# A change to a kernel

A Trainium2 kernel in raw Bass. Each change is traced through the code before it is run; then its result is given, and at the end why.

## The inputs

From the reference program:

~~~python
D_MODEL = 1024
BATCH = 1
SEQ = 256
DEPTH = 2
HEAD_DIM = 64
ATT_HEADS = D_MODEL // HEAD_DIM
ATT_WIDTH = ATT_HEADS * HEAD_DIM
ROT_DIM = HEAD_DIM // 4
ROPE_THETA = 500000.0
DILATED_PATTERNS = ((128, 1), (512, 4), (2048, 16))
MAX_REACH = 2048
Q_BLOCK = 128
SSM_WIDTH = D_MODEL // 2
SSM_GROUP = 16
SSM_GROUPS = SSM_WIDTH // SSM_GROUP
SSM_STATE = 64
POOL_WIDTH = 2 * D_MODEL
POOL_WINDOWS = (2, 4, 8, 16)
POOL_GROUP = POOL_WIDTH // len(POOL_WINDOWS)
EVEN_IN = 4 * ATT_WIDTH + 2 * SSM_WIDTH
EVEN_OUT = ATT_WIDTH + SSM_WIDTH
ODD_IN = 2 * POOL_WIDTH
N_EVEN = (DEPTH + 1) // 2
N_ODD = DEPTH // 2
RMS_EPS = 1e-6
RET_HEAD_DIM = 128
RET_WIDTH = D_MODEL // 2
RET_HEADS = RET_WIDTH // RET_HEAD_DIM
HGRN_HEAD_DIM = 128
HGRN_WIDTH = D_MODEL - RET_WIDTH
HGRN_HEADS = HGRN_WIDTH // HGRN_HEAD_DIM
MIX_WIDTH = RET_WIDTH + HGRN_WIDTH
IN_WIDTHS = [RET_WIDTH] * 4 + [HGRN_WIDTH] * 5
IN_COLS = sum(IN_WIDTHS)
RET_CHUNK = 128
HGRN_CHUNK = 64
ROPE_BASE = 10000.0
def setup_inputs(seed=0):
    out = dict(first_inputs(seed))
    for name, value in second_inputs(seed + 1).items():
        if name != "x":
            out[name + "_2"] = value
    return out
def setup_inputs(seed=0):
    import zlib
    import numpy as np
    out = dict(_drawn_inputs(seed))
    spreads = {}
    factors = {'ssm_a_re': 8.0,
     'ssm_glu_b': 5.917,
     'norm1_g_2': 2.822,
     'ret_norm_g_2': 6.363,
     'hgrn_norm_g_2': 6.573,
     'lower_bounds_2': 8.0,
     'norm2_g_2': 4.292,
     'final_norm_g_2': 2.832}
    for name, (base, spread) in spreads.items():
        noise = np.random.default_rng([zlib.crc32(name.encode()), seed]).standard_normal(out[name].shape)
        drawn = base * np.exp(spread * noise) if base else spread * noise
        out[name] = __import__('jax').numpy.asarray(drawn.astype(out[name].dtype))
    for name, factor in factors.items():
        out[name] = (out[name] * factor).astype(out[name].dtype)
    return out
~~~

## The kernel

This version passes the check below. Parts that the changes do not touch are left out, as marked.

~~~python
from contextlib import ExitStack
import math
import numpy as np
import concourse.bass as bass
from concourse import mybir
F32 = mybir.dt.float32
F32R = mybir.dt.float32r
U8 = mybir.dt.uint8
ALU = mybir.AluOpType
ACT = mybir.ActivationFunctionType
X = mybir.AxisListType.X
P = 128
S = 256
D = 1024
NT = S // P
DC = D // P
HEADS, HD = 16, 64
# ... lines 18 to 23 stand in the diff
LEVELS = 8
NE, CAP, FF = 16, 32, 1024
EPS = 1e-6
# ... lines 27 to 32 left out
ROUND = 12582912.0
TURN = 6.283185
VEC = {}
# ... lines 36 to 49 stand in the diff
NCON = _at
def constants():
    con = np.zeros((P, NCON), np.float32)
    put = lambda name, a: con.__setitem__((slice(None), slice(*CON[name])), np.asarray(a, np.float32).reshape(P, -1))
    put("ident", np.eye(P))
    i, j = np.arange(S)[:, None], np.arange(S)[None, :]
    d = i - j
    mult = (d <= 128).astype(float) + ((d % 4 == 0) & (d <= 512)) + ((d % 16 == 0) & (d <= 2048))
    logm = np.where((d >= 0) & (mult > 0), np.log(np.maximum(mult, 1)), MASKED)
    put("attmask", np.concatenate([logm[:P, :P], logm[P:, :]], 1))
    pos = np.arange(S, dtype=np.float32)
    inv = (np.float32(500000.0) ** (-np.arange(0, ROT, 2, dtype=np.float32) / ROT)).astype(np.float32)
    ang = pos[:, None] * inv[None, :]
# ... lines 63 to 69 stand in the diff
    put("rot_s", tok(np.sin(ang)))
    put("quarter", np.full((P, 1), 0.25))
    put("round", np.full((P, 1), ROUND))
    put("unround", np.full((P, 1), -ROUND))
    put("slots", np.broadcast_to(np.arange(1, CAP + 1), (P, CAP)))
# ... lines 75 to 82 left out
    decay = dec.reshape(RH, NT, P, S).transpose(2, 0, 1, 3).astype(np.float32)
    a, b = np.arange(P)[:, None], np.arange(P)[None, :]
    masks = np.zeros((P, LEVELS, P), np.float32)
    masks[:, 0] = a == b
    for l in range(1, LEVELS):
# ... lines 88 to 94 stand in the diff
        self.eng, self.sem, self.n = eng, sem, 0
    def go(self, ins):
        self.n += 1
        ins.then_inc(self.sem, 1)
    def settle(self):
        self.eng.wait_ge(self.sem, self.n)
    def link(self, ins):
        self.go(ins)
        self.settle()
def build(nc, a, out):
    with ExitStack() as ctx:
        def sb(name, shape, dt=F32):
            return ctx.enter_context(nc.sbuf_tensor(name, shape, dt))
        def sem(name):
            return ctx.enter_context(nc.semaphore(name))
        WORK = 17920
        shared = [("ring", [P, RING, SLOT]), ("xs", [P, NT, D]), ("xT", [P, DC, S]), ("work", [P, WORK])]
        with ExitStack() as names:
            ring, xs, xT, work = [names.enter_context(nc.sbuf_tensor(n, shape, F32)) for n, shape in shared]
        ring_r, xs_r, xT_r, work_r = [sb(n + "_parts", shape, F32R) for n, shape in shared]
        x = sb("x", [P, NT, D])
        row = sb("row", [P, D])
# ... lines 117 to 121 left out
        DP = [ctx.enter_context(nc.psum_tensor(f"dense{i}", [P, 2, 512], F32)) for i in range(2)]
        WB = [ctx.enter_context(nc.psum_tensor(f"bank{i}", [P, 512], F32)) for i in range(4)]
        def vc(name, c=None):
            lo, hi = VEC[name]
            return vec[:, lo:hi] if c is None else vec[:, lo + c:lo + c + 1]
        def cn(name):
            lo, hi = CON[name]
            return con[:, lo:hi]
        ident = cn("ident")
        def area(at, pattern, **sizes):
            n = 1
            for v in sizes.values():
                n *= v
            assert at + n <= WORK, (at, n)
            return work[:, at:at + n].rearrange(pattern, **sizes)
        q_tok = area(0, "p (i n) -> p i n", i=NT, n=D)
        k_tok = area(2048, "p (i n) -> p i n", i=NT, n=D)
        v_tok = area(4096, "p (i n) -> p i n", i=NT, n=D)
        gaT = area(6144, "p (c s) -> p c s", c=8, s=S)
        uT = area(8192, "p (c s) -> p c s", c=4, s=S)
        gsT = area(9216, "p (c s) -> p c s", c=4, s=S)
# ... lines 143 to 162 stand in the diff
        sg = area(16896, "p (c s) -> p c s", c=4, s=S)
        esc = [area(14336 + 384 * b, "p (k n) -> p k n", k=3, n=P) for b in range(2)]
        escT = [area(15104 + 384 * b, "p (k n) -> p k n", k=3, n=P) for b in range(2)]
# ... lines 166 to 223 left out
        zeros = area(5504, "p (n) -> p n", n=P)
        stat = sb("stat", [P, 8, 8])
# ... lines 226 to 257 left out
        unit_done = sem("unit_done")
# ... lines 259 to 271 left out
        PIECES = 8
# ... lines 273 to 280 left out
        def slot_of(u, parts=None):
            _, k, n = units[u]
# ... lines 283 to 299 left out
        bmat_in = sem("bmat_in")
        cmat_in = sem("cmat_in")
        pool_in = sem("pool_in")
        row_in = sem("row_in")
        act_own, dve_own, pool_own = sem("act_own"), sem("dve_own"), sem("pool_own")
# ... lines 305 to 310 left out
        dense_out = sem("dense_out")
        eps_set = sem("eps_set")
        gated = sem("gated")
        pv_done = sem("pv_done")
# ... lines 315 to 328 stand in the diff
        tiny_v = sem("tiny_v")
        qk_ps = sem("qk_ps")
        qk_sb = sem("qk_sb")
# ... lines 332 to 390 left out
        def _(sp):
# ... lines 392 to 402 left out
            for l in range(2):
# ... lines 404 to 407 left out
                def load_moe(e, j, turn=None):
# ... lines 409 to 416 left out
                    else:
                        sp.wait_ge(unit_done, free_at(place[u]))
# ... lines 419 to 435 left out
            sp.dma_start(out.rearrange("(i p) n -> p i n", p=P), xs[:]).then_inc(out_sent, 16)
            sp.wait_ge(out_sent, 16)
        @block.gpsimd
        def _(gp):
# ... lines 440 to 462 stand in the diff
                for i in range(NT):
                    x1, x2 = hv[:, i, :, 0:8], hv[:, i, :, 8:16]
                    cc = cn("rope_c").rearrange("p (i c) -> p i c", i=NT)[:, i:i + 1, :].to_broadcast([P, HEADS, 8])
                    ss = cn("rope_s").rearrange("p (i c) -> p i c", i=NT)[:, i:i + 1, :].to_broadcast([P, HEADS, 8])
                    t4 = [rtmp[:, n * P:(n + 1) * P].rearrange("p (h c) -> p h c", c=8) for n in range(4)]
# ... lines 468 to 471 left out
                    g.tensor_tensor(x1, t4[0], t4[1], ALU.subtract).then_inc(rope_done, 1)
                    g.tensor_tensor(x2, t4[2], t4[3], ALU.add).then_inc(rope_done, 1)
                    gp.wait_ge(rope_done, 4 * w + 2 * i + 2)
            def low_part(u):
                hi, lo = slot_of(u, True)
                full = slot_of(u)
                nk, half = units[u][1], units[u][1] * units[u][2] // PIECES
                pieces = [(k, slice(n, n + half)) for k in range(nk) for n in range(0, units[u][2], half)]
                if u in POOL_HIGH:
                    gp.wait_ge(landed[slot_no[u]], 16 * count_in[u])
                    gp.wait_ge(unit_done, free_at(high_place[u]))
# ... lines 483 to 485 left out
                else:
                    gp.wait_ge(hi_done, SCALAR_HIGH.index(u) + 1)
                for k, n in pieces:
                    g.tensor_tensor(lo[:, k, n], full[:, k, n], hi[:, k, n].bitcast(F32),
                                    ALU.subtract).then_inc(pool_lo_done, 1)
            low_part(9)
            gp.wait_ge(x_hi_done, 1)
            g.tensor_tensor(x0_lo, xT[:].rearrange("p c (i s) -> p c i s", i=NT),
# ... lines 494 to 499 stand in the diff
            low_part(12)
            gp.wait_ge(pv_done, HEADS)
            gp.dma_start(poolm, a["pool_mat"].rearrange("p (w n) -> p w n", w=4)).then_inc(pool_in, 16)
            low_part(13)
            gp.wait_ge(x_ready, 2)
            gp.dma_start(row[:], a["post_norm"][1:2, :].partition_broadcast(P)).then_inc(row_in, 16)
            gp.wait_ge(x_ready, 4)
            n_rot = 0
            for l in range(2):
                for w, t in enumerate((rq_tok, rk_tok)):
                    gp.wait_ge(dense_out, 26 + 11 * l + 7 + w)
                    hv = t.rearrange("p i (h c) -> p i h c", c=RD)
                    for i in range(NT):
# ... lines 513 to 520 left out
                        g.tensor_tensor(x1, t4[0], t4[1], ALU.subtract).then_inc(rot_done, 1)
                        g.tensor_tensor(x2, t4[2], t4[3], ALU.add).then_inc(rot_done, 1)
# ... lines 523 to 535 left out
        def _(act):
# ... lines 537 to 557 left out
            def tok_out(u, dst, lo, scale=1.0, d=None):
                act.wait_ge(unit_done, u + 1)
                s.activation(dst[:, :, lo:lo + 512], DP[u % 2 if d is None else d][:], ACT.Copy, scale=scale).then_inc(dense_out, 1)
            def t_out(u, dst, c0, func=ACT.Copy, d=None):
                act.wait_ge(unit_done, u + 1)
                s.activation(dst[:, c0:c0 + 4, :], DP[u % 2 if d is None else d][:].rearrange("p b (c s) -> p (b c) s", c=2),
                             func).then_inc(dense_out, 1)
# ... lines 565 to 570 left out
            s.activation(small[:, 1, :], vc("log_dt"), ACT.Exp).then_inc(tiny, 1)
            act.wait_ge(tiny, 1)
            s.activation(small[:, 2, :], small[:, 1, :], ACT.Ln).then_inc(tiny, 1)
            act.wait_ge(tiny_v, 1)
            s.activation(small[:, 5, :], small[:, 4, :], ACT.Exp).then_inc(tiny, 1)
            act.wait_ge(tiny, 3)
# ... lines 577 to 587 stand in the diff
                             bias=nmax[:, h, 0:1], accum_out=esum[:, h, 0:1]).then_inc(sc_exp, 1)
                s.activation(esc[h % 2][:, 1:3, :], esc[h % 2][:, 1:3, :], ACT.Exp, scale=-1.0,
                             bias=nmax[:, h, 1:2], accum_out=esum[:, h, 1:2]).then_inc(sc_exp, 1)
            def high_part(u):
                act.wait_ge(landed[place[u] % RING], 16 * count_in[u])
# ... lines 593 to 615 stand in the diff
                s.activation(dst, WB[b % 4][:].rearrange("p (c s) -> p c s", c=2), ACT.Copy).then_inc(qk_sb, 1)
            s.activation(x0_hi, xT[:], ACT.Copy).then_inc(x_hi_done, 1)
            t_out(7, gsT, 0, ACT.Silu)
            for h in range(HEAD_STEPS[8][-1] - 1):
                exps(h)
            act.wait_ge(unit_done, 9)
            for c in range(4):
                s.activation(sg[:, c, :], DP[0][:, c // 2, (c % 2) * S:(c % 2 + 1) * S], ACT.Sigmoid,
                             bias=vc("glu_b", c)).then_inc(dense_out, 1)
# ... lines 625 to 656 left out
            for l in range(2):
# ... lines 658 to 669 left out
                def mixed_keys(n):
                    half = 1 << (n - 1)
# ... lines 672 to 733 left out
        def _(dve):
            own = Chain(dve, dve_own)
            v = nc.vector
            tt, ts, stt = v.tensor_tensor, v.tensor_scalar, v.scalar_tensor_tensor
# ... lines 738 to 777 left out
            def sm(n):
                return small[:, n, :]
            dve.wait_ge(tiny, 2)
            own.link(tt(sm(3), vc("log_dt"), sm(2), ALU.subtract))
            own.link(stt(sm(3), sm(3), 1.0, sm(1), ALU.add, ALU.mult))
            tt(sm(4), vc("a_re"), sm(3), ALU.mult).then_inc(tiny_v, 1)
# ... lines 784 to 789 left out
            ts(sm(0), sm(12), 1.0 / (2 * math.pi), None, ALU.mult).then_inc(phi_ready, 1)
# ... lines 791 to 795 left out
            own.link(tt(sm(8), sm(8), sm(10), ALU.subtract))
            tt(sm(9), sm(0), sm(11), ALU.subtract).then_inc(tiny_v, 1)
            dve.wait_ge(tiny, 4)
            own.link(tt(sm(6), sm(4), sm(6), ALU.subtract))
# ... lines 800 to 866 stand in the diff
                for i in range(NT):
                    src = WB[3][:].rearrange("p (h i n) -> p i h n", h=4, i=NT)[:, i]
                    rec = erec[:, 4 * hb:4 * hb + 4, i:i + 1].to_broadcast([P, 4, HD])
# ... lines 870 to 872 left out
            for h in range(HEADS + 1):
                if h < HEADS:
# ... lines 875 to 877 left out
                    v.tensor_tensor_reduce(esc[h % 2][:, 0, :], WB[h % 2][:, 0:P], am[:, 0:P], -1.0, -MASKED,
                                           ALU.add, ALU.min, nmax[:, h, 0:1]).then_inc(sc_max, 1)
# ... lines 880 to 895 left out
            for b in range(4):
                dve.wait_ge(at_ps, b + 1)
                both = slice(2 * b, 2 * b + 2)
# ... lines 899 to 938 left out
            for l in range(2):
# ... lines 940 to 942 left out
                flat = lambda t: t.rearrange("p h s -> p (h s)")
# ... lines 944 to 970 left out
                def operands(n):
                    half = 1 << (n - 2)
                    nb = RH * S // (2 * half)
                    M, D0 = 2 * nb, DEC_AT[n - 2]
                    both = [[RH * S + half, 2], [2 * half, nb], [1, half]]
                    return (view(Q2_AT, both), view(D0 + 1, [[M - 1, 2], [2, nb], [0, half]]),
                            view(K2_AT, both), view(D0 + M + 1, [[-(M + 1), 2], [2, nb], [0, half]]))
                def lengthen_keys(n):
                    if n <= LEVELS:
                        _, _, kv, by = operands(n)
# ... lines 981 to 986 left out
                for n in range(2, LEVELS + 1):
                    dve.wait_ge(lv_ps, 9 * l + n)
                    dve.wait_ge(lv_ready, LV * l + 2 * n)
                    qv, by, _, _ = operands(n)
# ... lines 991 to 1017 left out
                def merge(k):
                    gain, gate = ((f"ret_{l}", rgT), (f"hgrn_{l}", hgT))[k]
                    for b in range(2):
                        dve.wait_ge(gm_ps, 4 * l + 2 * (1 - k) + b + 1)
                        both = slice(4 * k + 2 * b, 4 * k + 2 * b + 2)
# ... lines 1023 to 1118 left out
        def _(pe):
            mm, tr = nc.tensor.matmul, nc.tensor.transpose
# ... lines 1121 to 1165 left out
            def rows_unit(u, act_T, first, last_unit, slots=()):
# ... lines 1167 to 1181 left out
                last.then_inc(unit_done, 1)
            count = {"xs": 0, "xT": 0}
            def transpose_x(i):
                count["xs"] += 1
                pe.wait_ge(xs_ready, count["xs"])
# ... lines 1187 to 1198 left out
                tile_in_xT()
            pe.wait_ge(small_in, 32)
            for i in range(NT):
# ... lines 1202 to 1235 stand in the diff
                    for i in range(NT):
                        ch = 2 * (b % 4) + c
                        last = tr(WB[b % 4][:, (2 * c + i) * P:(2 * c + i + 1) * P], src[:, i, ch * P:(ch + 1) * P], ident)
                last.then_inc(qk_ps, 1)
            def head_step(h):
                if h == 0:
                    pe.wait_ge(qk_sb, 8)
                if h < HEADS:
# ... lines 1244 to 1247 left out
                    mm(WB[h % 2][:, P:3 * P], qT[r, c, P:S], kT[r, c, :], start=True, stop=True).then_inc(sc_ps, 1)
# ... lines 1249 to 1256 left out
                if h >= 2:
# ... lines 1258 to 1265 left out
                    mm(o[:, 1, :], e[:, 1, :], vh[:, 0, :], start=True, stop=False)
                    mm(o[:, 1, :], e[:, 2, :], vh[:, 1, :], start=False, stop=True).then_inc(pv_done, 1)
            def at(step, n):
                return lambda: step(n)
# ... lines 1270 to 1282 stand in the diff
                    t_unit(m, xT, DP[m % 2], [[at(qk_transposes, 2 * c), at(qk_transposes, 2 * c + 1)] for c in range(4)])
                else:
                    if m == 8:
                        pe.wait_ge(yg_ready, 4)
# ... lines 1287 to 1291 left out
            pe.wait_ge(dense_out, 14)
# ... lines 1293 to 1340 left out
            for l in range(2):
# ... lines 1342 to 1346 left out
                def level(n):
# ... lines 1348 to 1352 left out
                    for tl in range(NT):
                        for h in range(RH):
                            o = WB[2 * (n % 2) + tl][:, h * P:(h + 1) * P]
                            here = h * S + tl * P
# ... lines 1357 to 1361 left out
                            else:
                                half = 1 << (n - 1)
# ... lines 1364 to 1477 left out
                def expert(e, j0, turn=None, more=True):
# ... lines 1479 to 1506 left out
                    for j in range(2):
                        w = in_place(4 + j)
                        for qq in range(2):
                            for b in range(2):
                                q = 2 * j + qq
                                for r in range(4):
                                    at = qq * 2 * FF + b * FF + 256 * r
                                    last = mm(WB[3][32 * r:32 * r + 32, 0:256], hidT[:, b, 32 * q:32 * q + 32],
                                              w[:, at:at + 256], start=q == 0 and b == 0, stop=q == 3 and b == 1,
                                              skip_group_check=True)
# ... lines 1517 to 1536 left out
def layout(inputs):
    g = {k: np.asarray(v) for k, v in inputs.items()}
    cols = lambda v: v.reshape(-1, P).T
# ... lines 1540 to 1546 stand in the diff
    for l in range(2):
        parts[f"n1_{l}"] = cols(g["norm1_g_2"][l])
        parts[f"n2_{l}"] = cols(g["norm2_g_2"][l])
        parts[f"n2p_{l}"] = n2p(g["norm2_g_2"][l])
        parts[f"ret_{l}"] = cols(g["ret_norm_g_2"][l])
# ... lines 1552 to 1566 stand in the diff
def kernel(**inputs):
    import concourse.bacc as _bacc
# ... lines 1569 to 1578 left out
~~~

## The check

Each version is built for the chip and then run in the instruction-level simulator with its race detector on. The run must end, and the outputs must be finite and agree with the reference within bounds. A version can fail by a data race, a semaphore race, a deadlock, NaN or inf, wrong values, a read of memory that it has not written, or a refusal by the build. The simulator fills memory that was never written with NaN and refuses most reads of bytes that still belong to an earlier tile.

## Change 1, to the kernel above

~~~diff
--- before.py
+++ after.py
@@ -18,6 +18,8 @@
 ROT = HD // 4
 SSM_W, SSM_G, SSM_H, SSM_N = 512, 32, 16, 64
 SSM_TILES = SSM_G * SSM_N // P
+SL = 4
+SB = S // SL
 WINDOWS = (2, 4, 8, 16)
 POOL_W = 2048
 RH, RD = 4, 128
@@ -36,14 +38,14 @@
 _at = 0
 for _name, _n in [("pre0", 8), ("pre1", 8), ("n1_0", 8), ("n1_1", 8), ("n2_0", 8), ("n2_1", 8),
                   ("n2p_0", 8), ("n2p_1", 8), ("ret_0", 4), ("hgrn_0", 4), ("ret_1", 4), ("hgrn_1", 4),
-                  ("pscale", 16), ("glu_b", 4), ("ssm_d", 4), ("lb0", 4), ("lb1", 4),
+                  ("pscale", 16), ("glu_b", 4), ("ssm_d", 16), ("lb0", 4), ("lb1", 4),
                   ("a_re", 16), ("a_im", 16), ("log_dt", 16)]:
     VEC[_name] = (_at, _at + _n)
     _at += _n
 NVEC = _at
 CON = {}
 _at = 0
-for _name, _n in [("ident", P), ("attmask", 3 * P), ("rope_c", NT * 8), ("rope_s", NT * 8), ("time", S),
+for _name, _n in [("ident", P), ("attmask", 3 * P), ("rope_c", NT * 8), ("rope_s", NT * 8), ("block_start", SB), ("not_first", SB), ("none", 3 * 32),
                   ("rot_c", NT * 64), ("rot_s", NT * 64), ("slots", CAP), ("quarter", 1), ("round", 1), ("unround", 1)]:
     CON[_name] = (_at, _at + _n)
     _at += _n
@@ -63,7 +65,8 @@
     tok = lambda a: a.reshape(NT, P, -1).transpose(1, 0, 2)
     put("rope_c", tok(np.cos(ang)))
     put("rope_s", tok(np.sin(ang)))
-    put("time", np.broadcast_to(pos, (P, S)))
+    put("block_start", np.broadcast_to(SL * np.arange(SB), (P, SB)))
+    put("not_first", np.broadcast_to(np.arange(SB) > 0, (P, SB)))
     inv = (np.float32(10000.0) ** (-np.arange(64, dtype=np.float32) / 64)).astype(np.float32)
     ang = pos[:, None] * inv[None, :]
     put("rot_c", tok(np.cos(ang)))
@@ -88,7 +91,8 @@
         h = 1 << (l - 1)
         masks[:, l] = (a // (2 * h) == b // (2 * h)) & (a // h != b // h)
     return con, pool.reshape(P, -1), decay.reshape(P, -1), masks.reshape(P, -1)
-STATE_SLOT = [0, 1] + [4 + (23 - 4) * n // (SSM_TILES - 1) for n in range(SSM_TILES)]
+SSM_STEPS = {1: "U", 2: "G0 G1 G2 G3", 3: "G4 G5 G6 G7", 4: "V0 V1", 6: "T0 T1", 7: "T2 T3", 10: "V2", 11: "Y0", 12: "V3 R0",
+             13: "Y1", 14: "R1", 15: "Y2", 16: "R2", 17: "Y3", 18: "R3"}
 HEAD_STEPS = {8: (0, 1, 2, 2, 3), 9: (3, 4, 5, 7, 8), 10: (8, 9, 10, 12, 13), 11: (13, 14, 15, 17, 18)}
 class Chain:
     def __init__(self, eng, sem):
@@ -143,20 +147,25 @@
         qT = area(10240, "p (c s) -> p c s", c=8, s=S)
         kT = area(12288, "p (c s) -> p c s", c=8, s=S)
         mT0 = q_tok.rearrange("p i n -> p (i n)").rearrange("p (c s) -> p c s", c=8)
-        turns = area(10240, "p (f s) -> p f s", f=2, s=S)
-        whole = area(10752, "p (f s) -> p f s", f=2, s=S)
-        frac = [area(11264 + 512 * b, "p (f s) -> p f s", f=2, s=S) for b in range(2)]
-        cs = [area(12288 + 512 * b, "p (f s) -> p f s", f=2, s=S) for b in range(2)]
-        mulc = area(13312, "p (f s) -> p f s", f=2, s=S)
-        muls = area(13824, "p (f s) -> p f s", f=2, s=S)
-        drive = area(14336, "p (f s) -> p f s", f=2, s=S)
-        scan = area(14848, "p (f s) -> p f s", f=2, s=S)
-        state = [area(15360, "p (f s) -> p f s", f=2, s=S), xs[:, 0, 0:512].rearrange("p (f s) -> p f s", f=2)]
-        bmat = area(15872, "p (c f n) -> p c f n", c=4, f=2, n=P)
+        B_AT, C_AT = 10240, 2048
+        bpow = [area(B_AT + 2048 * f, "p (t n) -> p t n", t=SSM_TILES, n=P) for f in range(2)]
+        cpow = [area(C_AT + 2048 * f, "p (t n) -> p t n", t=SSM_TILES, n=P) for f in range(2)]
+        cs = area(6144, "p (f n) -> p f n", f=2, n=SSM_TILES * SB)
+        u_steps = area(8192, "p (c i b) -> p c i b", c=4, i=SL, b=SB)
+        u_blocks = area(9216, "p (t b) -> p t b", t=SSM_TILES, b=SB)
+        y_blocks = u_blocks
+        state = [area(14336 + 512 * k, "p (f n) -> p f n", f=2, n=4 * SB) for k in range(2)]
+        by_sin = area(15360, "p (f n) -> p f n", f=2, n=4 * SB)
+        by_cos = area(15872, "p (f n) -> p f n", f=2, n=4 * SB)
+        bmat = xs[:, 0, :].rearrange("p (t f m) -> p t f m", f=2, t=SSM_TILES)
         cmat = xs[:, 1, :].rearrange("p (f t m) -> p f t m", f=2, t=SSM_TILES)
-        ceff = area(16896, "p (f t m) -> p f t m", f=2, t=SSM_TILES, m=32)
+        within = [xs[:, 1, P * t:P * t + P] for t in range(8)] + [area(16896 + P * t, "p (n) -> p n", n=P) for t in range(8)]
         small = sb("small", [P, 16, 16])
         rtmp = sb("rtmp", [P, 512])
+        whole = rtmp[:].rearrange("p (f n) -> p f n", f=2)
+        by_re = area(16896, "p (f t m) -> p f t m", f=2, t=SSM_TILES, m=32)
+        by_im = row[:].rearrange("p (f t m) -> p f t m", f=2, t=SSM_TILES)
+        steps = row[:].rearrange("p (t b) -> p t b", t=SSM_TILES)
         eps = sb("eps", [P, 1])
         warm = sb("warm", [P, 1])
         yg = uT
@@ -315,14 +324,21 @@
         rope_done = sem("rope_done")
         frac_ready = sem("frac_ready")
         phi_ready = sem("phi_ready")
-        ceff_ready = sem("ceff_ready")
+        bpow_ready = sem("bpow_ready")
+        cpow_ready = sem("cpow_ready")
         cs_ready = sem("cs_ready")
-        cs_used = sem("cs_used")
-        bu_ps = sem("bu_ps")
-        bu_used = sem("bu_used")
+        u_ps = sem("u_ps")
+        u_sb = sem("u_sb")
+        bt_ps = sem("bt_ps")
+        bt_sb = sem("bt_sb")
+        within_ps = sem("within_ps")
+        within_sb = sem("within_sb")
+        drive_ps = sem("drive_ps")
+        drive_used = sem("drive_used")
+        yb_sb = sem("yb_sb")
+        yt_ps = sem("yt_ps")
         state_ready = sem("state_ready")
         y_ps = sem("y_ps")
-        yd_ready = sem("yd_ready")
         yg_ready = sem("yg_ready")
         ssm_done = sem("ssm_done")
         tiny = sem("tiny")
@@ -440,23 +456,21 @@
             own = Chain(gp, pool_own)
             g = nc.gpsimd
             gp.wait_ge(x_in, 16)
-            gp.dma_start(bmat, a["ssm_b"].rearrange("p (c f n) -> p c f n", c=4, f=2)).then_inc(bmat_in, 16)
-            gp.dma_start(row[:], a["post_norm"][0:1, :].partition_broadcast(P)).then_inc(row_in, 16)
             gp.wait_ge(xt_ps, 4)
+            gp.dma_start(bmat, a["ssm_b"].rearrange("p (t f m) -> p t f m", f=2, t=SSM_TILES)).then_inc(bmat_in, 16)
             gp.dma_start(cmat, a["ssm_c"].rearrange("p (f t m) -> p f t m", f=2, t=SSM_TILES)).then_inc(cmat_in, 16)
             gp.wait_ge(small_in, 32)
             gp.wait_ge(phi_ready, 1)
-            for i in range(SSM_TILES):
-                own.link(g.tensor_tensor(turns[:, 1, :], cn("time"), small[:, 0, i:i + 1].to_broadcast([P, S]), ALU.mult))
-                own.link(g.tensor_tensor(turns[:, 0, :], turns[:, 1, :], cn("quarter").to_broadcast([P, S]), ALU.add))
-                flat = whole.rearrange("p f s -> p (f s)")
-                own.link(g.tensor_tensor(flat, turns.rearrange("p f s -> p (f s)"), cn("round").to_broadcast([P, 2 * S]),
-                                         ALU.add))
-                own.link(g.tensor_tensor(flat, flat, cn("unround").to_broadcast([P, 2 * S]), ALU.add))
-                if i >= 2:
-                    gp.wait_ge(cs_ready, i - 1)
-                g.tensor_tensor(frac[i % 2], turns, whole, ALU.subtract).then_inc(frac_ready, 1)
-                gp.wait_ge(frac_ready, i + 1)
+            for c in range(4):
+                angle = cs[:, :, 4 * SB * c:4 * SB * (c + 1)]
+                own.link(g.tensor_tensor(angle[:, 1, :].rearrange("p (t b) -> p t b", t=4),
+                                         cn("block_start").unsqueeze(1).to_broadcast([P, 4, SB]),
+                                         small[:, 0, 4 * c:4 * c + 4].unsqueeze(2).to_broadcast([P, 4, SB]), ALU.mult))
+                own.link(g.tensor_tensor(angle[:, 0, :], angle[:, 1, :], cn("quarter").to_broadcast([P, 4 * SB]), ALU.add))
+                own.link(g.tensor_tensor(whole, angle, cn("round").unsqueeze(1).to_broadcast([P, 2, 4 * SB]), ALU.add))
+                own.link(g.tensor_tensor(whole, whole, cn("unround").unsqueeze(1).to_broadcast([P, 2, 4 * SB]), ALU.add))
+                g.tensor_tensor(angle, angle, whole, ALU.subtract).then_inc(frac_ready, 1)
+                gp.wait_ge(frac_ready, c + 1)
             for w, t in enumerate((q_tok, k_tok)):
                 gp.wait_ge(dense_out, 3 + 2 * w)
                 hv = t.rearrange("p i (h c) -> p i h c", c=HD)
@@ -494,6 +508,7 @@
                             x0_hi.bitcast(F32).rearrange("p c (i s) -> p c i s", i=NT), ALU.subtract).then_inc(x_lo_done, 1)
             low_part(10)
             gp.wait_ge(ssm_done, 1)
+            gp.dma_start(row[:], a["post_norm"][0:1, :].partition_broadcast(P)).then_inc(row_in, 16)
             own.link(g.tensor_copy(gs_hi, gsT))
             g.tensor_tensor(gs_lo, gsT, gs_hi.bitcast(F32), ALU.subtract).then_inc(gs_lo_done, 1)
             low_part(11)
@@ -577,11 +592,26 @@
             s.activation(small[:, 6, :], small[:, 5, :], ACT.Ln).then_inc(tiny, 1)
             act.wait_ge(tiny_v, 2)
             s.activation(small[:, 8:10, :], small[:, 8:10, :], ACT.Sin, scale=TURN).then_inc(tiny, 1)
-            def sincos(i):
-                act.wait_ge(frac_ready, i + 1)
-                if i >= 2:
-                    act.wait_ge(cs_used, i - 1)
-                s.activation(cs[i % 2], frac[i % 2], ACT.Sin, scale=TURN).then_inc(cs_ready, 1)
+            def sincos(c):
+                act.wait_ge(frac_ready, c + 1)
+                angle = cs[:, :, 4 * SB * c:4 * SB * (c + 1)]
+                s.activation(angle, angle, ACT.Sin, scale=TURN).then_inc(cs_ready, 1)
+            def blocks_in(half):
+                act.wait_ge(u_ps, 1)
+                s.activation(u_blocks[:, 8 * half:8 * half + 8, :], WB[half][:].rearrange("p (t b) -> p t b", t=8),
+                             ACT.Copy).then_inc(u_sb, 1)
+            def bpow_transposed(k):
+                act.wait_ge(bt_ps, k + 1)
+                both = bass.AP(tensor=cs.tensor, offset=B_AT + 2 * k * P, ap=[[WORK, P], [2048, 2], [P, 2], [1, P]])
+                s.activation(both, WB[2 + k % 2][:].rearrange("p (f t n) -> p f t n", f=2, t=2), ACT.Copy).then_inc(bt_sb, 1)
+            def gelu(c):
+                act.wait_ge(y_ps, c + 1)
+                s.activation(y_blocks[:, 4 * c:4 * c + 4, :], WB[2 + c % 2][:, 0:S].rearrange("p (t b) -> p t b", t=4),
+                             ACT.Gelu_apprx_tanh).then_inc(yb_sb, 1)
+            def tokens_out(c):
+                act.wait_ge(yt_ps, c + 1)
+                s.activation(yg[:, c, :].rearrange("p (b i) -> p i b", i=SL),
+                             WB[2 + c % 2][:, S:2 * S].rearrange("p (i b) -> p i b", i=SL), ACT.Copy).then_inc(yg_ready, 1)
             def exps(h):
                 act.wait_ge(sc_max, 2 * h + 2)
                 s.activation(esc[h % 2][:, 0:1, :], esc[h % 2][:, 0:1, :], ACT.Exp, scale=-1.0,
@@ -593,23 +623,32 @@
                 if high_place[u] > place[u]:
                     act.wait_ge(unit_done, free_at(high_place[u]))
                 s.activation(slot_of(u, True)[0], slot_of(u), ACT.Copy).then_inc(hi_done, 1)
-            t_out(0, uT, 0)
+            act.wait_ge(unit_done, 1)
+            s.activation(u_steps, DP[0][:].rearrange("p z (c b i) -> p (z c) i b", c=2, i=SL), ACT.Copy).then_inc(dense_out, 1)
             act.wait_ge(masks_set, 1)
-            for m in range(1, 7):
-                for i in range(SSM_TILES):
-                    if STATE_SLOT[i] // 4 == m - 1:
-                        sincos(i)
-                if m >= 5:
-                    high_part(m + 4)
-                if m < 3:
-                    tok_out(m, q_tok, 512 * (m - 1), HD ** -0.5)
-                elif m < 5:
-                    tok_out(m, k_tok, 512 * (m - 3))
-                else:
-                    tok_out(m, v_tok, 512 * (m - 5))
+            for half in range(2):
+                blocks_in(half)
+            for k in range(SSM_TILES // 2):
+                bpow_transposed(k)
             for c in range(4):
-                act.wait_ge(yd_ready, c + 1)
-                s.activation(yg[:, c, :], yg[:, c, :], ACT.Gelu_apprx_tanh).then_inc(yg_ready, 1)
+                sincos(c)
+            tok_out(1, q_tok, 0, HD ** -0.5)
+            tok_out(2, q_tok, 512, HD ** -0.5)
+            gelu(0)
+            act.wait_ge(y_ps, 4)
+            tok_out(3, k_tok, 0)
+            tokens_out(0)
+            gelu(1)
+            tokens_out(1)
+            gelu(2)
+            tok_out(4, k_tok, 512)
+            tokens_out(2)
+            gelu(3)
+            tokens_out(3)
+            high_part(9)
+            tok_out(5, v_tok, 0)
+            high_part(10)
+            tok_out(6, v_tok, 512)
             for b in range(8):
                 act.wait_ge(qk_ps, b + 1)
                 dst = (qT if b < 4 else kT)[:, 2 * (b % 4):2 * (b % 4) + 2, :]
@@ -800,67 +839,81 @@
             own.link(stt(sm(5), sm(6), 1.0, sm(5), ALU.add, ALU.mult))
             dve.wait_ge(masks_in, 16)
             v.tensor_copy(masks[:].rearrange("p l n -> p (l n)"), raw_masks).then_inc(masks_set, 1)
-            def effective_c():
-                dve.wait_ge(tiny, 5)
-                dve.wait_ge(cmat_in, 16)
-                own.go(tt(sm(1), sm(5), sm(8), ALU.mult))
-                own.link(tt(sm(2), sm(5), sm(9), ALU.mult))
-                own.go(ts(sm(1), sm(1), -1.0, None, ALU.add))
-                own.go(tt(sm(10), vc("a_re"), vc("a_re"), ALU.mult))
-                own.link(tt(sm(11), vc("a_im"), vc("a_im"), ALU.mult))
-                own.link(tt(sm(10), sm(10), sm(11), ALU.add))
-                own.link(v.reciprocal(sm(10), sm(10)))
-                own.go(tt(sm(11), sm(1), vc("a_re"), ALU.mult))
-                own.go(tt(sm(12), sm(2), vc("a_im"), ALU.mult))
-                own.go(tt(sm(13), sm(2), vc("a_re"), ALU.mult))
-                own.link(tt(sm(14), sm(1), vc("a_im"), ALU.mult))
-                own.go(tt(sm(11), sm(11), sm(12), ALU.add))
-                own.link(tt(sm(13), sm(13), sm(14), ALU.subtract))
-                own.go(tt(sm(11), sm(11), sm(10), ALU.mult))
-                own.link(tt(sm(13), sm(13), sm(10), ALU.mult))
-                kr = sm(11).unsqueeze(2).to_broadcast([P, 16, 32])
-                ki = sm(13).unsqueeze(2).to_broadcast([P, 16, 32])
-                t1 = mulc.rearrange("p f s -> p (f s)").rearrange("p (t m) -> p t m", t=16)
-                t2 = muls.rearrange("p f s -> p (f s)").rearrange("p (t m) -> p t m", t=16)
-                own.go(tt(t1, cmat[:, 0], kr, ALU.mult))
-                own.link(tt(t2, cmat[:, 1], ki, ALU.mult))
-                own.link(tt(ceff[:, 0], t1, t2, ALU.subtract))
-                own.go(tt(t1, cmat[:, 0], ki, ALU.mult))
-                own.link(tt(t2, cmat[:, 1], kr, ALU.mult))
-                stt(ceff[:, 1], t1, -1.0, t2, ALU.mult, ALU.subtract).then_inc(ceff_ready, 1)
-                dve.wait_ge(ceff_ready, 1)
-            for i in range(SSM_TILES):
-                cosb = cs[i % 2][:, 0:1, :].to_broadcast([P, 2, S])
-                sinb = cs[i % 2][:, 1:2, :].to_broadcast([P, 2, S])
-                bu = WB[i % 2][:].rearrange("p (f s) -> p f s", f=2)
-                dve.wait_ge(cs_ready, i + 1)
-                dve.wait_ge(bu_ps, i + 1)
-                own.go(tt(mulc, bu, cosb, ALU.mult))
-                tt(muls, bu, sinb, ALU.mult).then_inc(bu_used, 1)
+            own.go(tt(sm(1), sm(5), sm(5), ALU.mult))
+            dve.wait_ge(tiny, 5)
+            own.go(tt(sm(3), sm(5), sm(8), ALU.mult))
+            own.link(tt(sm(4), sm(5), sm(9), ALU.mult))
+            own.go(tt(sm(2), sm(1), sm(1), ALU.mult))
+            over = lambda t: t.unsqueeze(1).unsqueeze(3).to_broadcast([P, 2, SSM_TILES, 32])
+            pair = lambda at: bass.AP(tensor=cs.tensor, offset=at, ap=[[WORK, P], [2048, 2], [P, SSM_TILES], [1, 32]])
+            def times(z, re, im):
+                own.go(tt(by_re, z, over(re), ALU.mult))
+                own.link(tt(by_im, z, over(im), ALU.mult))
+            dve.wait_ge(bmat_in, 16)
+            z = bmat.rearrange("p t f m -> p f t m")
+            for i in reversed(range(SL)):
+                times(z, sm(3), sm(4))
+                z = pair(B_AT + 32 * i)
+                own.go(tt(z[:, 0], by_re[:, 0], by_im[:, 1], ALU.subtract))
+                own.link(tt(z[:, 1], by_re[:, 1], by_im[:, 0], ALU.add))
+            v.memset(stat[:, 7, 0:1], 0.0).then_inc(bpow_ready, 1)
+            own.go(ts(sm(1), sm(3), -1.0, None, ALU.add))
+            own.go(tt(sm(10), vc("a_re"), vc("a_re"), ALU.mult))
+            own.link(tt(sm(11), vc("a_im"), vc("a_im"), ALU.mult))
+            own.link(tt(sm(10), sm(10), sm(11), ALU.add))
+            own.link(v.reciprocal(sm(10), sm(10)))
+            own.go(tt(sm(11), sm(1), vc("a_re"), ALU.mult))
+            own.go(tt(sm(12), sm(4), vc("a_im"), ALU.mult))
+            own.go(tt(sm(13), sm(4), vc("a_re"), ALU.mult))
+            own.link(tt(sm(14), sm(1), vc("a_im"), ALU.mult))
+            own.go(tt(sm(11), sm(11), sm(12), ALU.add))
+            own.link(tt(sm(13), sm(13), sm(14), ALU.subtract))
+            own.go(tt(sm(11), sm(11), sm(10), ALU.mult))
+            own.link(tt(sm(13), sm(13), sm(10), ALU.mult))
+            dve.wait_ge(cmat_in, 16)
+            times(cmat, sm(11), sm(13))
+            z = pair(C_AT)
+            own.go(tt(z[:, 0], by_re[:, 0], by_im[:, 1], ALU.subtract))
+            own.link(stt(z[:, 1], by_im[:, 0], -1.0, by_re[:, 1], ALU.mult, ALU.subtract))
+            for d in range(1, SL):
+                times(z, sm(3), sm(4))
+                z = pair(C_AT + 32 * d)
+                own.go(tt(z[:, 0], by_re[:, 0], by_im[:, 1], ALU.add))
+                own.link(tt(z[:, 1], by_re[:, 1], by_im[:, 0], ALU.subtract))
+            v.memset(stat[:, 7, 0:1], 0.0).then_inc(cpow_ready, 1)
+            tt(steps, sm(2).unsqueeze(2).to_broadcast([P, SSM_TILES, SB]),
+               cn("not_first").unsqueeze(1).to_broadcast([P, SSM_TILES, SB]), ALU.mult).then_inc(dve_own, 1)
+            own.n += 1
+            for t in range(SSM_TILES):
+                dve.wait_ge(within_ps, t // 4 + 1)
+                stt(within[t], ident, vc("ssm_d", t), WB[2 + t // 4 % 2][:, P * (t % 4):P * (t % 4) + P], ALU.mult,
+                    ALU.add).then_inc(within_sb, 1)
+            own.settle()
+            for c in range(4):
+                here = slice(4 * SB * c, 4 * SB * (c + 1))
+                cosb = cs[:, 0:1, here].to_broadcast([P, 2, 4 * SB])
+                sinb = cs[:, 1:2, here].to_broadcast([P, 2, 4 * SB])
+                drive = WB[c % 2][:].rearrange("p (f n) -> p f n", f=2)
+                st = state[c % 2]
+                dve.wait_ge(cs_ready, c + 1)
+                dve.wait_ge(drive_ps, c + 1)
+                if c >= 2:
+                    dve.wait_ge(y_ps, c - 1)
+                own.go(tt(st, drive, cosb, ALU.mult))
+                tt(by_sin, drive, sinb, ALU.mult).then_inc(drive_used, 1)
                 own.settle()
-                dve.wait_ge(bu_used, i + 1)
-                own.go(tt(drive[:, 0, :], mulc[:, 0, :], muls[:, 1, :], ALU.add))
-                own.link(tt(drive[:, 1, :], mulc[:, 1, :], muls[:, 0, :], ALU.subtract))
-                r = small[:, 5, i:i + 1].to_broadcast([P, S])
+                dve.wait_ge(drive_used, c + 1)
+                own.go(tt(by_cos[:, 0, :], st[:, 0, :], by_sin[:, 1, :], ALU.add))
+                own.link(tt(by_cos[:, 1, :], st[:, 1, :], by_sin[:, 0, :], ALU.subtract))
+                r = steps[:, 4 * c:4 * c + 4, :].rearrange("p t b -> p (t b)")
                 for f in range(2):
-                    own.go(v.tensor_tensor_scan(scan[:, f, :], r, drive[:, f, :], 0.0, ALU.mult, ALU.add))
+                    own.go(v.tensor_tensor_scan(st[:, f, :], r, by_cos[:, f, :], 0.0, ALU.mult, ALU.add))
                 own.settle()
-                own.go(tt(mulc, scan, cosb, ALU.mult))
-                tt(muls, scan, sinb, ALU.mult).then_inc(cs_used, 1)
-                own.settle()
-                dve.wait_ge(cs_used, i + 1)
-                if i >= 2:
-                    dve.wait_ge(y_ps, i - 1)
-                tt(state[i % 2][:, 0, :], mulc[:, 0, :], muls[:, 1, :], ALU.subtract).then_inc(state_ready, 1)
-                tt(state[i % 2][:, 1, :], mulc[:, 1, :], muls[:, 0, :], ALU.add).then_inc(state_ready, 1)
-                dve.wait_ge(state_ready, 2 * i + 2)
-                if i == 0:
-                    effective_c()
-                if i % 4 == 3:
-                    c = i // 4
-                    dve.wait_ge(y_ps, i + 1)
-                    stt(uT[:, c, :], uT[:, c, :], vc("ssm_d", c), WB[2 + c % 2][:, 0:S], ALU.mult,
-                        ALU.add).then_inc(yd_ready, 1)
+                own.go(tt(by_cos, st, cosb, ALU.mult))
+                own.link(tt(by_sin, st, sinb, ALU.mult))
+                tt(st[:, 0, :], by_cos[:, 0, :], by_sin[:, 1, :], ALU.subtract).then_inc(state_ready, 1)
+                tt(st[:, 1, :], by_cos[:, 1, :], by_sin[:, 0, :], ALU.add).then_inc(state_ready, 1)
+                dve.wait_ge(state_ready, 2 * c + 2)
             def spread_heads(hb):
                 dve.wait_ge(pv_done, 4 * hb + 4)
                 own.link(v.reciprocal(erec[:, 4 * hb:4 * hb + 4, :], esum[:, 4 * hb:4 * hb + 4, :]))
@@ -1202,34 +1255,79 @@
                 transpose_x(i)
             tile_in_xT()
             tile_in_xT()
-            def bu(i):
-                c, j = i // 4, i % 4
-                if i >= 2:
-                    pe.wait_ge(bu_used, i - 1)
-                r = slice(32 * j, 32 * j + 32)
+            tiles_of = lambda c: range(4 * c, 4 * c + 4)
+            def blocks(_):
+                pe.wait_ge(dense_out, 1)
+                for c in range(4):
+                    for i in range(SL):
+                        for j in range(4):
+                            t, r = 4 * c + j, slice(32 * j, 32 * j + 32)
+                            last = mm(WB[t // 8][32 * i:32 * i + 32, SB * (t % 8):SB * (t % 8) + SB], ident[r, r],
+                                      u_steps[r, c, i, :], start=True, stop=True)
+                last.then_inc(u_ps, 1)
+            def bpow_transposes(k):
+                pe.wait_ge(bpow_ready, 1)
+                if k >= 2:
+                    pe.wait_ge(bt_sb, k - 1)
                 for f in range(2):
-                    last = mm(WB[i % 2][:, f * S:(f + 1) * S], bmat[r, c, f, :], uT[r, c, :], start=True, stop=True)
-                last.then_inc(bu_ps, 1)
-            def cy(i):
-                c, j = i // 4, i % 4
-                pe.wait_ge(state_ready, 2 * i + 2)
-                if i == 0:
-                    pe.wait_ge(ceff_ready, 1)
-                if j == 0 and c >= 2:
-                    pe.wait_ge(yd_ready, c - 1)
-                o = WB[2 + c % 2][32 * j:32 * j + 32, 0:S]
-                mm(o, ceff[:, 0, i, :], state[i % 2][:, 0, :], start=True, stop=False)
-                mm(o, ceff[:, 1, i, :], state[i % 2][:, 1, :], start=False, stop=True).then_inc(y_ps, 1)
-            def state_step(n):
-                if n < SSM_TILES:
-                    bu(n)
-                if n >= 2:
-                    cy(n - 2)
+                    for t in range(2):
+                        last = tr(WB[2 + k % 2][:, (2 * f + t) * P:(2 * f + t + 1) * P], bpow[f][:, 2 * k + t, :], ident)
+                last.then_inc(bt_ps, 1)
+            def within_blocks(c):
+                if c == 0:
+                    pe.wait_ge(cpow_ready, 1)
+                if c >= 2:
+                    pe.wait_ge(within_sb, 4 * (c - 1))
+                else:
+                    pe.wait_ge(bt_sb, SSM_TILES // 2 - 1 + c)
+                for t in tiles_of(c):
+                    o = WB[2 + c % 2][:, P * (t % 4):P * (t % 4) + P]
+                    for i in range(1, SL):
+                        mm(o[32 * i:32 * i + 32, 0:32 * i], bmat[:, t, 0, :], cn("none")[:, 0:32 * i], start=True, stop=True)
+                    for f in range(2):
+                        for i in range(SL):
+                            last = mm(o[32 * i:32 * i + 32, 32 * i:P], bmat[:, t, f, :], cpow[f][:, t, 0:P - 32 * i],
+                                      start=f == 0, stop=f == 1, skip_group_check=True)
+                last.then_inc(within_ps, 1)
+            def drives(c):
+                if c == 0:
+                    pe.wait_ge(u_sb, 2)
+                    pe.wait_ge(bt_sb, SSM_TILES // 2)
+                if c >= 2:
+                    pe.wait_ge(drive_used, c - 1)
+                for f in range(2):
+                    for t in tiles_of(c):
+                        last = mm(WB[c % 2][:, (4 * f + t % 4) * SB:(4 * f + t % 4 + 1) * SB], bpow[f][:, t, :],
+                                  u_blocks[:, t, :], start=True, stop=True)
+                last.then_inc(drive_ps, 1)
+            def outputs(c):
+                pe.wait_ge(state_ready, 2 * c + 2)
+                if c < 2:
+                    pe.wait_ge(within_sb, 4 * (3 + c))
+                else:
+                    pe.wait_ge(yg_ready, c - 1)
+                    pe.wait_ge(within_sb, SSM_TILES)
+                for t in tiles_of(c):
+                    o, at = WB[2 + c % 2][:, SB * (t % 4):SB * (t % 4) + SB], SB * (t % 4)
+                    mm(o, within[t], u_blocks[:, t, :], start=True, stop=False, skip_group_check=True)
+                    for f in range(2):
+                        last = mm(o[:, 1:SB], cpow[f][:, t, :], state[c % 2][:, f, at:at + SB - 1], start=False, stop=f == 1,
+                                  skip_group_check=True)
+                last.then_inc(y_ps, 1)
+            def by_token(c):
+                pe.wait_ge(yb_sb, c + 1)
+                for i in range(SL):
+                    for t in tiles_of(c):
+                        r, j = slice(32 * i, 32 * i + 32), t % 4
+                        last = mm(WB[2 + c % 2][32 * j:32 * j + 32, S + SB * i:S + SB * i + SB], ident[r, r],
+                                  y_blocks[r, t, :], start=True, stop=True)
+                last.then_inc(yt_ps, 1)
+            SSM_STEP = {"U": blocks, "G": bpow_transposes, "T": within_blocks, "V": drives, "Y": outputs, "R": by_token}
             def qk_transposes(b):
                 src = q_tok if b < 4 else k_tok
                 if b == 0:
                     pe.wait_ge(rope_done, 8)
-                    pe.wait_ge(yd_ready, 4)
+                    pe.wait_ge(yg_ready, 4)
                 if b >= 4:
                     pe.wait_ge(qk_sb, b - 3)
                 for c in range(2):
@@ -1270,13 +1368,10 @@
             read_out = (1, 2, 3, 4, 5, 6, 7, 8, 12, 13, 14)
             t_unit(0, xT, DP[0])
             for m in range(1, 11):
-                if m == 1:
-                    pe.wait_ge(dense_out, 1)
-                    pe.wait_ge(bmat_in, 16)
-                else:
+                if m > 1:
                     pe.wait_ge(dense_out, read_out[m - 2])
                 if m < 7:
-                    slots = [[at(state_step, n) for n in range(len(STATE_SLOT)) if STATE_SLOT[n] == 4 * (m - 1) + c]
+                    slots = [[at(SSM_STEP[w[0]], int(w[1:] or 0)) for w in SSM_STEPS.get(4 * (m - 1) + c, "").split()]
                              for c in range(4)]
                     token_unit(m, xT[:].rearrange("p k (i s) -> p k i s", i=NT), DP[m % 2], slots)
                 elif m == 7:
@@ -1540,7 +1635,7 @@
     states = lambda v: v.reshape(SSM_TILES, P).T
     n2p = lambda v: v.reshape(P, DC)
     parts = {"pre0": cols(g["pre_norm"][0]), "pre1": cols(g["pre_norm"][1]),
-             "pscale": cols(g["pool_scale"][0]), "glu_b": cols(g["ssm_glu_b"][0]), "ssm_d": cols(g["ssm_d"][0]),
+             "pscale": cols(g["pool_scale"][0]), "glu_b": cols(g["ssm_glu_b"][0]), "ssm_d": np.tile(g["ssm_d"][0].reshape(SSM_TILES, 32).T, (SL, 1)),
              "lb0": cols(g["lower_bounds_2"][0]), "lb1": cols(g["lower_bounds_2"][1]),
              "a_re": states(g["ssm_a_re"][0]), "a_im": states(g["ssm_a_im"][0]),
              "log_dt": states(np.repeat(g["ssm_log_dt"][0], SSM_N))}
@@ -1552,15 +1647,15 @@
         parts[f"hgrn_{l}"] = cols(g["hgrn_norm_g_2"][l])
     out = {n: np.ascontiguousarray(g[n]) for n in _WEIGHTS}
     out["vectors"] = np.ascontiguousarray(np.concatenate([parts[n] for n in VEC], axis=1))
-    b = np.zeros((4, 4, 2, SSM_H, 2, 2, SSM_N), np.float32)
+    b = np.zeros((2, SSM_N, SSM_TILES, 2, 2, SSM_H), np.float32)
     c = np.zeros((2, SSM_N, 2, SSM_TILES, 2, SSM_H), np.float32)
     for f, (bn, cname) in enumerate((("ssm_b_re", "ssm_c_re"), ("ssm_b_im", "ssm_c_im"))):
-        bb = g[bn][0].reshape(4, 4, 2, SSM_N, SSM_H)
+        bb = g[bn][0].reshape(SSM_TILES, 2, SSM_N, SSM_H)
         cc = g[cname][0].reshape(SSM_TILES, 2, SSM_H, SSM_N)
         for e in range(2):
-            b[:, :, e, :, f, e, :] = bb[:, :, e].transpose(0, 1, 3, 2)
+            b[e, :, :, f, e, :] = bb[:, e].transpose(1, 0, 2)
             c[e, :, f, :, e, :] = cc[:, e].transpose(2, 0, 1)
-    out["ssm_b"] = np.ascontiguousarray(b.reshape(4, P, 2, P).transpose(1, 0, 2, 3).reshape(P, -1))
+    out["ssm_b"] = b.reshape(P, -1)
     out["ssm_c"] = c.reshape(P, -1)
     out["constants"], out["pool_mat"], out["decay"], out["pair_masks"] = constants()
     return out
~~~

### Trace

1. Hunks in order.
- Constants: adds `SL=4`, `SB=64`; `ssm_d` becomes 16 columns; `time` is replaced by `block_start`, `not_first` and `none`.
- `STATE_SLOT` is replaced by the `SSM_STEPS` table.
- Areas: `bpow` at 10240, `cpow` at 2048, `cs` at 6144, `u_steps` at 8192, `u_blocks`/`y_blocks` at 9216, `state` at 14336, `by_sin`/`by_cos` at 15360/15872, `within` in xs row 1 and at 16896, `by_re` at 16896, `by_im` and `steps` in `row`.
- Semaphores: new names, and `y_ps` now counts groups.
- Pool: bmat DMA moved behind `xt_ps`, angles in four groups, the first post_norm DMA moved behind `ssm_done`.
- ACT: new helper functions and a new queue order.
- DVE: powers of A, the within blocks, a scan over 64 blocks.
- PE: U, G, T, V, Y and R steps in WB[0..3]; the unit loop reads the table.
- Layout: `ssm_d` tiled, `ssm_b` transposed.

2. Constants. `con` starts as zeros, so the never-put `none` holds written zeros. `SB * 2 + 96` columns follow the slices in CON. `vc("ssm_d", t)` indexes 0..15 over 16 columns. `np.tile(reshape(16,32).T, (4,1))` gives [128,16], which fits.

3. Areas. bpow spans 10240..14336, state 14336..15360, by_sin and by_cos 15360..16384, within 8..15 16896..17920 = WORK. cpow spans 2048..6144, which is all of `k_tok` and `v_tok`. Is k_tok written while PE still reads cpow? ACT has `act.wait_ge(y_ps, 4)` before `tok_out(3, k_tok, 0)`, so the overlap is guarded. What that wait costs is for the ACT and PE queues below.

4. Row and xs. `by_im` and `steps` use `row`; the post_norm DMA now follows `ssm_done`. bmat and cmat go into xs after `xt_ps` reaches 4. within 0..7 overwrite cmat, whose only reader is DVE's `times(cmat, ...)`, earlier on the same engine and followed by links.

5. DVE maths. The first loop stores i=3 as B·A and i=0 as B·A^4. `cpow` d=0..3 holds C·K·A^d, with K the complex factor in `sm(11)` and `sm(13)`, and with the imaginary part negated: `by_re0 + by_im1` and `by_re1 - by_im0` are right for that sign. The scan coefficient is sm(2) = r^4, zeroed at each tile's block 0 by `not_first`, so one scan over 256 elements covers four tiles. `sm(2)` is a `go`, and the later links settle it before `steps`. The angle 4·b·phi matches `block_start`.

6. Early PE steps. U (key 1, m=1) waits `dense_out` 1, from ACT's `u_steps` copy. G0..G7 wait `bpow_ready` and `bt_sb` k-1; ACT runs `blocks_in` twice and then `bpow_transposed` 0..7. V0 and V1 (key 4, m=2) wait `u_sb` 2 and `bt_sb` 8. T0 waits `bt_sb` 7, the last bank 2 copy (k=6), and T1 waits 8. T2 waits `within_sb` 4. No cycle so far: m=2 needs `dense_out` 1, and ACT has not yet met a wait on Y.

7. Are the U matmuls safe? They put row tiles j=0..3 into the same quadrant of one bank. The Trainium skill's PSUM page warns that different row tiles writing one bank × quadrant at once collide. The R steps do it again, with `ident[r, r]` over i. Nothing but PE queue order separates them, and whether the simulator models this overlap is not visible. This stays a possible fault.

8. PSUM bits. In T, each output quadrant i gets `start=f == 0` and then accumulates for f=1; the next tile's start clears bits of finished columns only. In Y, the start covers all 64 columns of the tile, and both f matmuls accumulate into 1..63 before the next start. These hold.

9. ACT and PE from the first Y on. ACT's queue is:
`tok_out(1)`, `tok_out(2)`, `gelu(0)`, `act.wait_ge(y_ps, 4)`, `tok_out(3)`, `tokens_out(0)`, `gelu(1)`, ...
`outputs(c)` ends in one `last.then_inc(y_ps, 1)`, so Y0..Y3 give 1..4 and nothing else printed in the new path increments `y_ps`.

Keys are `4 * (m - 1) + c`. V2 is key 10 and Y0 key 11 (m=3). Y0 waits `state_ready` 2 and `within_sb` 12; DVE supplies both, so y_ps becomes 1. For m=4 PE waits `dense_out` `read_out[2]` = 3, met by units 0, 1 and 2. Key 12 runs V3 (`drive_used` 2) and R0 (`yb_sb` 1, from `gelu(0)`, which needs only y_ps 1). Key 13 runs Y1: `state_ready` 4, `within_sb` 16. y_ps is 2.

10. Key 14 runs R1: `pe.wait_ge(yb_sb, c + 1)` with c=1, so `yb_sb` 2. That comes from `gelu(1)`, which stands behind `act.wait_ge(y_ps, 4)` on ACT. y_ps is 2, and its next increments are Y2 (key 15) and Y3 (key 17), both behind R1 in PE's queue. PE waits for ACT and ACT waits for PE.

11. Could another engine break it? `yb_sb` is raised only in `gelu`, and DVE never increments `y_ps`. DVE may finish c=2 and c=3, since those wait `y_ps` 1 and 2, but that raises neither `yb_sb` nor `y_ps`. Further cycles lie behind the first. Y2 waits `yg_ready` 1 from `tokens_out(0)`, also behind the ACT wait. And m=5, which holds Y3, first waits `dense_out` `read_out[3]` = 4, which is `tok_out(3)`, behind the same wait. So the order of the R steps alone does not explain it; `y_ps` 4 is unreachable from this point of ACT's queue.

12. Remaining places, briefly. `gelu(c)` overwrites only tiles 4c.. of `u_blocks`, after V(c) and Y(c) have read them. `tokens_out` writes the uT area, whose `u_steps` readers ended with `u_ps`. `cs` lies in gaT, whose units come later. The partition step of the hand-built APs is WORK, one row, with later dims inside the row.

13. Weighing. The hang is certain on every schedule, since it rests on queue order and unique increments. The row tile overlap in U and R comes earlier in time but only if the checker models it. The forecast is that the run stops with PE at R1 on `yb_sb` 2 and ACT on `y_ps` 4: a deadlock.

Verdict before the run: it deadlocks (chance of passing: 3 in 100).

### Result

The version failed with a data race.

~~~text
PsumBankConflict: PSUM bank conflict (core 0): PE WRITE(bank0) and the earlier PE WRITE(bank0) both use PSUM bank 4, partitions 0-31, and nothing orders them: the earlier instruction is PE instruction #53 and engine PE is only synchronized with PE instructions through #48. PSUM collision: two Tensor Engine matmuls from different row tiles (stationary operands at SBUF partitions 0 and 32, tiling mode 32x32) write the same PSUM bank quadrant (partitions 0-31 and 0-31) without ordering. The PE array runs different row tiles of one tiling mode concurrently; on trn2 this is NRT error 1004 (PSUM_COLLISION) at 4 or more fp32 columns per matmul and silently wrong sums at 1-2 columns.
Prior Instruction I-2650 :  PE Matmult wait:S[dense_out]>=1 out=[dt.float32@bank0_set:[[512, 32], [1, 64]]] in=[dt.float32@work_set+8192:[[17920, 32], [1, 64]], dt.float32@con_set:[[1059, 32], [1, 32]]] start_tensor_calc=True stop_tensor_calc=True tile_size=(32, 32) tile_position=(0, 0) 
Current Instruction I-2651 :  PE Matmult out=[dt.float32@bank0_set+64:[[512, 32], [1, 64]]] in=[dt.float32@work_set+581632:[[17920, 32], [1, 64]], dt.float32@con_set+33920:[[1059, 32], [1, 32]]] start_tensor_calc=True stop_tensor_calc=True tile_size=(32, 32) tile_position=(32, 0) 
~~~

## Trying a fix

Step 7's possible fault is real: PE #53 is U's j=0 matmul, and j=1 writes bank0's partitions 0-31 from row tile 32. R repeats it. Selecting through 128-row identity columns leaves one row tile. Steps 9-11 hold too, so the ACT queue is reordered around `y_ps`.

~~~diff
--- before.py
+++ after.py
@@ -636,13 +636,12 @@
             tok_out(2, q_tok, 512, HD ** -0.5)
             gelu(0)
-            act.wait_ge(y_ps, 4)
-            tok_out(3, k_tok, 0)
             tokens_out(0)
             gelu(1)
             tokens_out(1)
             gelu(2)
-            tok_out(4, k_tok, 512)
+            tok_out(3, k_tok, 0)
             tokens_out(2)
             gelu(3)
+            tok_out(4, k_tok, 512)
             tokens_out(3)
             high_part(9)
@@ -1263,6 +1262,6 @@
                         for j in range(4):
                             t, r = 4 * c + j, slice(32 * j, 32 * j + 32)
-                            last = mm(WB[t // 8][32 * i:32 * i + 32, SB * (t % 8):SB * (t % 8) + SB], ident[r, r],
-                                      u_steps[r, c, i, :], start=True, stop=True)
+                            last = mm(WB[t // 8][32 * i:32 * i + 32, SB * (t % 8):SB * (t % 8) + SB], ident[:, r],
+                                      u_steps[:, c, i, :], start=True, stop=True)
                 last.then_inc(u_ps, 1)
             def bpow_transposes(k):
@@ -1320,6 +1319,6 @@
                     for t in tiles_of(c):
                         r, j = slice(32 * i, 32 * i + 32), t % 4
-                        last = mm(WB[2 + c % 2][32 * j:32 * j + 32, S + SB * i:S + SB * i + SB], ident[r, r],
-                                  y_blocks[r, t, :], start=True, stop=True)
+                        last = mm(WB[2 + c % 2][32 * j:32 * j + 32, S + SB * i:S + SB * i + SB], ident[:, r],
+                                  y_blocks[:, t, :], start=True, stop=True)
                 last.then_inc(yt_ps, 1)
             SSM_STEP = {"U": blocks, "G": bpow_transposes, "T": within_blocks, "V": drives, "Y": outputs, "R": by_token}
~~~

U and R now use all 128 rows, with zeros outside the chosen 32, so only column tiles differ. `tok_out(3)` follows `gelu(2)`, hence `y_ps` 3, and overwrites `cpow` tiles 0-3 and 8-11 only; `tok_out(4)` follows `gelu(3)`, hence `y_ps` 4. m=5 gets `dense_out` 4 before Y3. The main risk is a further fault that the early stop hid, such as an overlap with an area in left-out lines. Chance of passing: 77 in 100.

The patched version passed the check.

The run confirms that U and R pass with one row tile, and that the new ACT queue ends; it does not test either hunk alone, and the patched version was not run on a chip. It cures both faults without a new wait. It gives up the 32-row operands, so four row tiles no longer share the array. The explicit `act.wait_ge(y_ps, 4)` goes, since `gelu(2)` and `gelu(3)` already supply the counts.

## Why change 1 failed

The Trainium skill's PSUM page lets different column tiles write one bank at once, but not different row tiles; queue order does not separate those, nor do disjoint columns. Before the change, `bu` also took its operands from row slices `r`, but neighbouring tiles went to `WB[0]` and `WB[1]` in turn, and a bank was used again only after a wait on `bu_used`. `cy` wrote its quadrants from 128-row operands.

The second fault has its own rule: a wait in one engine's queue must not need an increment that another engine can give only after something behind that wait. `cpow` lies under `k_tok` and `v_tok`, so each write into it must come after a wait for the last reader of the bytes written, and that wait must not stand ahead of the `gelu` and `tokens_out` calls that PE needs to reach its count.

A chip would be harmed by the overlap: each of these matmuls writes 64 fp32 columns, and the PSUM page gives error 1004 from 4 columns up. The version was not run on a chip.

The trace in hindsight. Step 7 found the place but left it open with "whether the simulator models this overlap is not visible", and step 13 ranked it below the hang "only if the checker models it". The first lines of `blocks` showed two adjacent matmuls with no wait, one bank, one quadrant and 64 columns each. The PSUM page calls this an error, and the check runs with a race detector on, so the overlap deserved more weight. U is key 1, ahead of R1 at key 14, so it is met first on every schedule.

The cycle of steps 9 to 11 holds by the code, though no run reached it. The patched version lacks it: `tokens_out(0)`, `gelu(1)` and `tokens_out(1)` precede any wait for Y2, and `tok_out(3, ...)` precedes the wait for Y3, so m=5 can start. Calling it the first failure was the error, not the cycle itself.

To carry over. When a change adds matmuls that use only part of the 128 rows and whose operands start at different partitions, list bank, output quadrant and row tile for each pair that only the PE queue orders, adjacent or not: in `by_token` the colliding pair stands four matmuls apart. Two row tiles of one tiling mode in one bank and quadrant with no ordering between them collide, even at disjoint columns and on the one PE queue.
